# A change to a kernel

A Trainium2 kernel in raw Bass. Each change is traced through the code before it is run; then its result is given, and at the end why.

## The inputs

From the reference program:

~~~python
D_MODEL = 1024
BATCH = 1
SEQ = 256
DEPTH = 2
N_A_LAYERS = DEPTH // 2
N_B_LAYERS = DEPTH - N_A_LAYERS
PLE_DIM = 256
D_FF = 2816
EPS = 1e-6
N_SUBNORMS = 8
MLSTM_HEADS = 4
MLSTM_DV = D_MODEL // MLSTM_HEADS
MLSTM_DK = MLSTM_DV // 2
MLSTM_CHUNK = 128
MLSTM_QK_W = MLSTM_HEADS * MLSTM_DK
MLSTM_IN = 2 * MLSTM_QK_W + 2 * D_MODEL + 2 * MLSTM_HEADS
DIFF_HEAD_DIM = 64
DIFF_HEADS = D_MODEL // (2 * DIFF_HEAD_DIM)
Q_BLOCK = 128
DEPTH_2 = 1
N_HEADS = 16
HEAD_DIM = 64
ATTN_WIDTH = N_HEADS * HEAD_DIM
MOBA_BLOCK = 256
MOBA_TOPK = 3
MOBA_QBLOCK = 32
SSD_EXPAND = 2
SSD_INNER = SSD_EXPAND * D_MODEL
SSD_HEAD_DIM = 64
SSD_HEADS = SSD_INNER // SSD_HEAD_DIM
SSD_GROUPS = 8
SSD_STATE = 128
SSD_CONV = 4
SSD_CHUNK = 256
SSD_GN = SSD_GROUPS * SSD_STATE
SSD_CONV_CH = SSD_INNER + 2 * SSD_GN
PEER_HEADS = 8
PEER_NKEYS = 128
PEER_EXPERTS = PEER_NKEYS * PEER_NKEYS
PEER_QDIM = 256
PEER_TOPK = 16
PEER_TBLOCK = 128
N_BRANCH = 2
DEPTH_3 = 1
CHUNK = 64
D_RNN = 1280
def setup_inputs(seed=0):
    out = dict(first_inputs(seed))
    for name, value in second_inputs(seed + 1).items():
        if name != "x":
            out[name + "_2"] = value
    for name, value in third_inputs(seed + 2).items():
        if name != "x":
            out[name + "_3"] = value
    return out
def setup_inputs(seed=0):
    import zlib
    import numpy as np
    out = dict(_drawn_inputs(seed))
    spreads = {}
    factors = {'norm1_g_2': 6.719,
     'q_norm_g_2': 8.0,
     'k_norm_g_2': 8.0,
     'conv_b_2': 7.612,
     'd_skip_2': 28.792,
     'ssd_norm_g_2': 8.0,
     'norm2_g_2': 8.0,
     'w_peer_q_2': 3.027,
     'peer_keys1_2': 3.084,
     'peer_keys2_2': 3.102,
     'peer_u_2': 3.336,
     'peer_v_2': 3.048,
     'mix_norm_post_3': 16.594,
     'conv_a_b_3': 4.171,
     'b_rg_a_3': 64.0,
     'b_rg_x_3': 64.0,
     'b_merge_3': 64.0,
     'ffn_norm_post_3': 17.246,
     'conv_f_b_3': 26.649,
     'mix_norm_pre_3': 3.971,
     'ffn_norm_pre_3': 3.968}
    for name, (base, spread) in spreads.items():
        noise = np.random.default_rng([zlib.crc32(name.encode()), seed]).standard_normal(out[name].shape)
        drawn = base * np.exp(spread * noise) if base else spread * noise
        out[name] = jnp.asarray(drawn.astype(out[name].dtype))
    for name, factor in factors.items():
        out[name] = (out[name] * factor).astype(out[name].dtype)
    return out
~~~

## The kernel

This version passes the check below. Parts that the changes do not touch are left out, as marked.

~~~python
import math
from contextlib import ExitStack
import numpy as np
import concourse.bass as bass
from concourse import mybir
F32 = mybir.dt.float32
F32R = mybir.dt.float32r
BF16 = mybir.dt.bfloat16
U32 = mybir.dt.uint32
ALU = mybir.AluOpType
ACT = mybir.ActivationFunctionType
AX = mybir.AxisListType
# ... lines 13 to 38 left out
    def mark(self, name=None):
        self.n += self.step
        if name is not None:
            if name in self.fresh:
                raise ValueError(f"{self.sem.name}: {name} twice")
            self.fresh.add(name)
            self.at[name] = self.n
        return self.sem, self.step
    def need(self, name):
        return self.sem, self.at[name] if self.known else self.at.get(name, 0)
# ... lines 49 to 72 left out
    def wait_ge(self, sem, value):
        if value > self.seen.get(sem.name, 0):
            self.h.wait_ge(sem, value)
            self.seen[sem.name] = value
# ... lines 77 to 79 left out
        for _ in range(self.steps):
# ... lines 81 to 94 left out
    for _ in range(n):
# ... lines 96 to 179 left out
        out.append(((8, 256), d["uT"][n // 2], [(128, g * 128, 256, 8, 128) for g in range(2)]))
    at["down pr"] = len(out)
    down(d["peer_v_2"][0], 128)
    w = d["w_in_3"][0]
    features(w, 1280, 4)
    features(w, 0, 10)
    features(w, 1792, 6)
    small(d["w_fo"], 0, 1, 96)
    features(w, 2560, 8)
    features(w, 3584, 8)
    tokens(w, 4608, 1024)
    features(w, 5648, 8)
    features(d["w_proj_a_3"][0], 0, 8, KT=10)
    features(w, 6672, 8)
    features(d["w_proj_b_3"][0], 0, 8)
    at["down m3"] = len(out)
    down(d["w_out_3"][0], 8)
    gated(d["w_up_3"][0], 24, 3072)
    at["down f3"] = len(out)
    down(d["w_down_3"][0], 24)
    return out, at
def groups_of(n):
    def until(m):
        return min(max(m - FIRST_HOT, 0) * 64 // (LAST_HOT - FIRST_HOT), 64)
    return range(until(n), until(n + 1))
def hot_at(n):
    return (0,) if n == FIRST_HOT - 1 else [g for g in groups_of(n) if g]
def weighed_before(f):
    return groups_of(f).stop
BAND = [(o, i) for o in range(10) for i in range(10)
        if 128 * i < 80 * ((128 * o + 127) // 80 + 1) and 128 * i + 128 > 80 * (128 * o // 80)]
SIGNALS = [
    "vec", "var", "row_sum", "x_sum", "x_var", "xn_low", "x_turned", "hid", "ffn_lo", "out_lo",
    "prob", "part", "chan",
    "act", "square", "x_square", "xn_high", "turn_hi", "hid_hi", "out_hi", "expd", "gated", "beside",
# ... lines 215 to 221 stand in the diff
        self.nc, self.d, self.out = nc, d, out
        (self.raw, self.halves, self.AR, self.part_at, self.XX, self.XF, self.cols, self.ident,
         self.identb, self.sel, self.iota, self.mask, self.st, self.xsel, self.ps, self.spill) = mem
        self.X = (self.XX[:, 0], self.XX[:, 1])
        sem = lambda n: ctx.enter_context(nc.semaphore(n))
        self.s = {n: Signal(sem(n), marks.setdefault(n, {}), known) for n in SIGNALS}
        self.dma = {n: Signal(sem("dma_" + n), marks.setdefault(n, {}), known, 16) for n in DMAS}
        self.raw_in = [sem(f"raw{r}_in") for r in range(NRAW)]
        self.hi_made, self.lo_made, self.piece_read = sem("hi_made"), sem("lo_made"), sem("piece_read")
        self.lo_pool = sem("lo_pool")
        emptied = [sem(f"emptied{b}") for b in range(8)]
        self.main = Banks([0, 1, 2, 3], emptied)
        self.aux = Banks([4, 5, 6, 7], emptied)
        self.full, self.row_read = {}, {}
        self.chunks, self.chunk_at = weight_chunks(d)
        self.pieces = [(c, i) for c, (_, _, ps) in enumerate(self.chunks) for i in range(len(ps))]
        self.last_piece = np.cumsum([len(ps) for _, _, ps in self.chunks]).tolist()
        self.first_after = {}
        down_of, kept, aside = {}, {}, {}
        for key, n in PIECES_OUT.items():
            first = self.last_piece[self.chunk_at["down " + key] - 1]
            self.first_after[key] = end = first + n
            for m in range(first, end):
                down_of[m] = key
            for i in range(LATE[key]):
                kept[end - LATE[key] + i] = end - 1
            for i, at in enumerate(ASIDE.get(key, ())):
                aside[end - (4 if key in ("p0", "p1") else LATE[key]) + i] = at, None
            for i, at in enumerate(FOLLOW.get(key, ())):
                aside[end + 4 + i] = at, end - 1
            if key in FOLLOW:
                for i in range(4):
                    kept[end + i] = end + 3
        self.home, self.before_in_ring, last = [], [], {}
        for n in range(len(self.pieces)):
# ... lines 257 to 277 left out
        self.slot, self.loads, self.before = [], [], []
# ... lines 279 to 291 left out
        self.half = self.st[:, 0:16]
# ... lines 293 to 304 left out
    def col(self, name, i=0, w=1):
        o, _, p = COL[name]
        return self.cols[0:p, o + i:o + i + w]
# ... lines 308 to 352 left out
def tensor_engine(k):
    nc, ps, X, d = k.nc, k.ps, k.X, k.d
# ... lines 355 to 363 left out
        _, hi, lo = k.piece(n)
        return n, hi, lo
    def filled(name, ins):
        sem, by = s["mm"].mark()
# ... lines 368 to 562 left out
                else:
                    b = main.take(pe, (key, a, f))
                for g in range(2 if key == "f3" else 0):
                    n, hi, lo = weights()
                    ins = tile_mms(ps[:, b, g * 256:g * 256 + 256], n, hi, lo, X, 0, 8, True, True, ready)
                    ins.then_inc(k.piece_read, 1)
                    k.full[key, a, f] = k.piece_read, n + 1
                if second and (a, f) == ("g", 2):
                    turn_back(key, first, ((key, "g", 0), (key, "u", 0)), aux if key == "f3" else main)
                if (a, f) == ("g", 4):
                    third(key)
    def hidden(key):
        return lambda t: [s["ffn_lo"].need((key, t - t % 2))]
    def out_halves(key):
        return lambda t: [s["out_lo"].need((key, t - t % 2))]
    def ffn(key, prev, third=nothing):
        turn_half(key + ".x", prev, 0)
        second = lambda: turn_half(key + ".x", prev, 1)
        if key == "f00":
            second()
        gated(key, 22, turned_x(key + ".x"), None if key == "f00" else second, third)
        down(key, 22, k.pair(0, 22), hidden(key))
    def turn_kv(_):
        for j in range(2):
            turn_half("kv.x", "p0", j)
    def shared_kv():
        kx, ready = k.pair(16384, 8), turned_x("kv.x")
        tokens("kv.v", 1024, kx, ready)
        for j in range(2):
            turn_half("df.x", "f10", j)
        return kx, ready
    def mlstm(prev):
        turn_half("ml.x", prev, 0)
        rx = turned_x("ml.x")
        qT, kT, vx = k.ar(0, 4, 256), k.ar(1024, 4, 256), k.ar(4096, 2, 4, 257)
        row = [k.AR[0:4, 6400 + 256 * i:6656 + 256 * i] for i in range(9)]
# ... lines 599 to 605 stand in the diff
            for i, r in enumerate((a_, m_)):
                for j in range(2):
                    ins = transpose(ps[:, b, i * 8 + j * 4:i * 8 + j * 4 + 4],
                                    r[:, j * 128:(j + 1) * 128], ident[0:4, 0:4])
            filled(("ml", "cols"), ins)
            yield
            for h in range(5):
                if h < 4:
                    b = aux.take(pe, ("ml", "w", h))
                    sel = bc(ident[0:4, h:h + 1], [4, 128])
                    mm(ps[:, b, 0:256], sel, nA, start=True, stop=False)
                    mm(ps[:, b, 0:256], identb[:], mkq2, start=False, stop=True)
                    mm(ps[:, b, 256:384], sel, nA[:, 128:256], start=True, stop=False)
                    ins = mm(ps[:, b, 256:384], identb[:], mkq, start=False, stop=True)
                    filled(("ml", "w", h), ins)
                    yield
                if h:
                    n = h - 1
                    b = aux.take(pe, ("ml", "p", n))
                    pe.wait_ge(*main.gone(("ml.k", 2)))
                    mm(ps[:, b, 0:256], kT[:, n, 0:128], qT[:, n, :], start=True, stop=True)
                    ins = mm(ps[:, b, 256:384], kT[:, n, 128:256], qT[:, n, 128:256],
                             start=True, stop=True)
                    filled(("ml", "p", n), ins)
                    yield
        def values(i):
            h, j = i // 2, i % 2
            b = aux.take(pe, ("ml", "v", i))
            pe.wait_ge(*aux.gone(("ml", "p", h)))
            pe.wait_ge(*main.gone(("ml.v", 512, 1)))
            pe.wait_ge(*s["vec"].need("ml.ones"))
            for q in range(j + 1):
                po = j * 128 if q == 0 else 256
                ins = mm(ps[:, b, 0:257], Pt[:, h, po:po + 128], vx[:, q, h, :], start=q == 0, stop=q == j)
            filled(("ml", "v", i), ins)
        first = four("ml.q", X, rx, lambda: turn_half("ml.x", prev, 1))
# ... lines 642 to 686 left out
    def turn_prob(name, D, need, banks=aux):
# ... lines 688 to 782 left out
    def mix2(prev):
# ... lines 784 to 826 left out
        def dt_cols():
            for _ in range(13):
                yield
            b = aux.take(pe, ("m2", "cols"))
# ... lines 831 to 835 left out
            filled(("m2", "cols"), ins)
# ... lines 837 to 902 left out
    def peer(prev):
# ... lines 904 to 908 left out
        pe.wait_ge(*k.dma["keys_in"].need(2))
# ... lines 910 to 952 left out
    def mix3(prev):
# ... lines 954 to 960 left out
        pe.wait_ge(*k.dma["rg_in"].need(1))
# ... lines 962 to 982 left out
            pe.wait_ge(*s["vec"].need("m3.cx"))
            mm(ps[:, b, 0:384], bc(less, [96, 128]), cx, start=True, stop=False)
            for o, n, q0 in ((0, 128, 0), (128, 256, 128)):
                mm(ps[:, b, o:o + n], cx[:, 128 + q0:256 + q0], bc(sel, [96, n]), start=False, stop=False)
                mm(ps[:, b, o:o + n], identb[:], mqk2 if n == 256 else mqk, start=False, stop=False)
                ins = mm(ps[:, b, o:o + n], qT[p0:p0 + 64, h // 2, q0:q0 + 128], kT[p0:p0 + 64, h // 2, 0:n],
                         start=False, stop=n == 256)
            filled(("m3", "s", h), ins)
        pe.begin(attend("m3", score, vv, yt, E_, dT, main.gone(("m3.v", 512, 1)),
                        lambda h: aux.gone(("m3", "s", h))), 2)
        features("m3.g0", 8, X, rx)
        features("m3.pa", 8, k.pair(4096, 10), lambda c: [s["out_lo"].need(("m3.ya", c - c % 5))], KT=10)
        features("m3.g1", 8, X, rx)
        pe.finish()
        features("m3.pb", 8, k.pair(17536, 8), lambda c: [aux.gone(("m3", "y", c - c % 2))])
        down("m3", 8, k.pair(0, 8), out_halves("m3.o"))
    def ffn3(prev):
        turn_half("f3.x", prev, 0)
        gated("f3", 24, turned_x("f3.x"), lambda: turn_half("f3.x", prev, 1))
        down("f3", 24, k.pair(0, 24), hidden("f3"))
    pe.wait_ge(*s["vec"].need("constants"))
    ffn("f00", "in")
    mlstm("f00")
    ffn("f01", "ml")
    ple("p0", "f01")
    ffn("f10", "p0", turn_kv)
    kx, kv_ready = shared_kv()
    diff("f10", kx, kv_ready)
    ffn("f11", "df")
    ple("p1", "f11")
    mix2("p1")
    peer("m2")
    mix3("pr")
    ffn3("m3")
def sync_engine(k):
# ... lines 1018 to 1028 stand in the diff
            i = ROW_LOADS.index(rows[c])
            if i > 1:
                sp.wait_ge(*k.row_read[ROW_LOADS[i - 2]])
            load(k.gb(i % 2), d["rpack"][ROWS.index(ROW_NAME[rows[c]]), :].partition_broadcast(128)) \
                .then_inc(*dma[f"gb{i % 2}"].mark(rows[c]))
        r, b = k.slot[c], k.before[c]
        if b is not None:
            for need in k.chunk_halved(b):
                sp.wait_ge(*need)
            if b == k.hot_after:
                sp.wait_ge(*k.full["pr.w", 63])
        p = src.shape[0]
        a, b = shape
        load(k.raw[0:p, r, 0:a * b].rearrange("p (a b) -> p a b", b=b), src) \
            .then_inc(k.raw_in[r], 16)
    for j in range(2):
        for h in range(2):
            sp.wait_ge(*s["x_sum"].need(("f3", j, h)))
            hs = slice(h * 512, (h + 1) * 512)
            load(k.out.rearrange("b (j p) n -> p (b j) n", p=128)[:, j, hs], k.x[:, j, hs]) \
                .then_inc(*dma["stored"].mark())
    sp.wait_ge(*dma["stored"].last())
def gpsimd_engine(k):
    nc, d, dma, s = k.nc, k.d, k.dma, k.s
    gp = On(nc.gpsimd)
    load = nc.gpsimd.dma_start
    st, half = k.st, k.half
    def inverse_root(dst, src, need, name):
        gp.wait_ge(*need)
        nc.gpsimd.tensor_tensor(dst, src, half[:, 0:src.shape[1]], ALU.pow).then_inc(*s["pow"].mark(name))
    def lower(n):
        src, hi, lo = k.piece(n)
        gp.wait_ge(k.hi_made, n + 1)
        nc.gpsimd.tensor_tensor(lo, src, hi.bitcast(F32), ALU.subtract).then_inc(k.lo_pool, 1)
    def residual(key, row, more):
        def first(j):
            if row:
                inverse_root(st[:, 26 + j:27 + j], st[:, 24 + j:25 + j], s["var"].need((key, j)), (key, j))
        def second(j):
            if more:
                inverse_root(st[:, 28 + j:29 + j], st[:, 22 + j:23 + j], s["x_var"].need((key, j)),
                             (key, "x", j))
        for j in range(2):
            first(j)
            second(j)
    def normed(prev):
# ... lines 1075 to 1081 stand in the diff
        n = 2 * h
        inverse_root(cc[:, 48 + n:50 + n], cc[:, 40 + n:42 + n], s["var"].need(("ml.h", h)), ("ml.h", h))
    residual("ml", True, True)
    normed("ml")
    load(k.ar(13312, 2, 256), d["pT"][0]).then_inc(*dma["pin"].mark(0))
    residual("f01", True, True)
    residual("p0", True, True)
    residual("f10", True, True)
    normed("f10")
    load(k.ar(12288, 256), d["rpack"][ROWS.index("misc"), 0:256].partition_broadcast(128)) \
        .then_inc(*dma["lam_in"].mark("lam"))
    sm = k.ar(12544, 64)
    for h in range(8):
        inverse_root(sm[:, 32 + 2 * h:34 + 2 * h], sm[:, 8 + 2 * h:10 + 2 * h], s["var"].need(("df.h", h)),
                     ("df.h", h))
    residual("df", True, True)
    normed("df")
    load(k.ar(13312, 2, 256), d["pT"][1]).then_inc(*dma["pin"].mark(1))
    residual("f11", True, True)
    residual("p1", True, True)
    normed("p1")
    load(k.ar(10240, 384), d["kpack"][:, 512:896]).then_inc(*dma["dist_in"].mark("dist"))
    sm = k.ar(10624, 128)
    for i in range(2):
        for j in range(2):
            o = 32 * i + 16 * j
            inverse_root(sm[:, 64 + o:80 + o], sm[:, o:o + 16], s["var"].need(("m2.qk", i)), ("m2.qk", i, j))
    cc = k.ar(25088, 256)
    for g in range(8):
        n = 2 * g
        inverse_root(cc[:, 144 + n:146 + n], cc[:, 128 + n:130 + n], s["var"].need(("m2.g", g)), ("m2.g", g))
    residual("m2", False, True)
    normed("m2")
    load(k.spill, k.x).then_inc(*dma["spilled"].mark("x"))
    B0 = 88 * 256
    for j in range(2):
        load(k.ar(B0 - 2048 + 1024 * j, 8, 128), d["keys"][j]).then_inc(*dma["keys_in"].mark(j + 1))
# ... lines 1119 to 1121 left out
    ih1, ih2, gw = k.xsel[:, 0:256], k.xsel[:, 256:512], k.xsel[:, 512:768]
    gp.wait_ge(*k.aux.gone(("pr", "sel", 1)))
    for need in k.chunk_halved(k.hot_after):
# ... lines 1125 to 1134 left out
    gp.wait_ge(*dma["spilled"].need("x"))
    load(k.x, k.spill).then_inc(*dma["refilled"].mark("x"))
    residual("pr", False, True)
    normed("pr")
    for i in range(2):
        load(k.ar((17536, 20864)[i], 26, 128), d["rg"][i]).then_inc(*dma["rg_in"].mark(i))
    residual("m3", True, True)
    residual("f3", True, False)
def vector_engine(k):
    nc, ps, X, st, x, XN, d = k.nc, k.ps, k.X, k.st, k.x, k.XN, k.d
    v, main, aux, s, full = On(nc.vector), k.main, k.aux, k.s, k.full
    te = nc.vector
# ... lines 1147 to 1160 left out
    def chained(ins, name=None):
        sem, by = step.mark(name)
        ins.then_inc(sem, by)
        v.wait_ge(*step.last())
# ... lines 1165 to 1188 left out
    def residual(key, src, banks, row, factor, more, arrive, pre=nothing):
# ... lines 1190 to 1194 left out
        def weighted(j, h):
            v.wait_ge(*arrive(j))
            v.wait_ge(*k.dma[f"gb{slot}"].need(key))
# ... lines 1198 to 1202 left out
        def variance(j):
            v.wait_ge(*s["square"].need((key, j, 0)))
            v.wait_ge(*(aux.gone((key, "o", 2 * j + 1)) if banks else s["square"].need((key, j, 1))))
            te.tensor_scalar(st[:, 24 + j:25 + j], st[:, 64 + 2 * j:65 + 2 * j], st[:, 65 + 2 * j:66 + 2 * j], 1e-6 / f2,
                             ALU.add, ALU.add).then_inc(*s["var"].mark((key, j)))
        def summed(j):
            v.wait_ge(*s["pow"].need((key, j)))
            for h, hs in sides:
                v.wait_ge(*(aux.gone((key, "o", 2 * j)) if banks and h == 0 else s["row_sum"].need((key, "r", j, h))))
                te.scalar_tensor_tensor(x[:, j, hs], XN[:, j, hs], st[:, 26 + j:27 + j], x[:, j, hs], ALU.mult, ALU.add) \
                    .then_inc(*s["x_sum"].mark((key, j, h)))
        def added(j):
            for h, hs in sides:
                v.wait_ge(*arrive(j))
                if key == "pr":
                    v.wait_ge(*k.dma["refilled"].need("x"))
                te.tensor_tensor(x[:, j, hs], x[:, j, hs], src(j, h), ALU.add) \
                    .then_inc(*aux.done((key, "o", 2 * j + h)))
        def x_moment(j):
            if more:
                v.wait_ge(*s["x_square"].need((key, j)))
                te.tensor_scalar(st[:, 22 + j:23 + j], st[:, 16 + 2 * j:17 + 2 * j], st[:, 17 + 2 * j:18 + 2 * j],
                                 1e-6, ALU.add, ALU.add).then_inc(*s["x_var"].mark((key, j)))
        def x_low(j):
            if more:
                v.wait_ge(*s["pow"].need((key, "x", j)))
                te.tensor_scalar(XN[:, j, 512:1024], x[:, j, 512:1024], st[:, 28 + j:29 + j], None, ALU.mult) \
# ... lines 1230 to 1355 left out
        chained(te.tensor_scalar(t1, t0, 1.0 / 19, None, ALU.mult))
        for n in (17, 15, 13, 11, 9, 7, 5, 3):
            chained(te.scalar_tensor_tensor(t1, t1, 1.0 / n, t0, ALU.add, ALU.mult))
            if n % 4 == 1:
                yield
        chained(te.scalar_tensor_tensor(e, t1, 1.0, e, ALU.add, ALU.mult))
        chained(te.tensor_scalar(e, e, 2.0, None, ALU.mult))
    def in_three(dst, src):
        low = [slice(g, g + 32) for g in (32, 64)]
        chained(te.tensor_copy(dst, src))
        for g in low:
            chained(te.tensor_tensor(src[g], src[g], dst[g].bitcast(F32), ALU.subtract))
        for g in low:
            chained(te.tensor_copy(dst[g], src[g]))
        chained(te.tensor_tensor(src[low[1]], src[low[1]], dst[low[1]].bitcast(F32), ALU.subtract))
        chained(te.tensor_copy(dst[low[1]], src[low[1]]))
    def mlstm(prev):
        vx = k.ar(4096, 2, 4, 257)
        row = [k.AR[0:4, 6400 + 256 * i:6656 + 256 * i] for i in range(9)]
        li, lf, e, r0, r1, ones, F_, a_, A_ = row
        m_, nA = e, r0
        ym, wT, Pt = k.ar(9216, 2, 1024), k.ar(11264, 4, 384), k.ar(12800, 4, 384)
        cc, tmp, oT, ymT = k.ar(18432, 64), k.ar(18560, 8, 256), k.ar(2048, 8, 256), k.pair(14336, 8)
        def gates():
            v.wait_ge(*s["act"].need("ml.e"))
            yield
            yield from log1p(e, r0, r1)
            yield
            chained(te.scalar_tensor_tensor(lf, lf, 0.0, e, ALU.min, ALU.subtract))
            chained(te.tensor_tensor_scan(F_, ones, lf, 0.0, ALU.mult, ALU.add))
            yield
            chained(te.tensor_tensor(a_, li, F_, ALU.subtract))
            chained(te.tensor_tensor_scan(A_, a_, a_, LOW, ALU.max, ALU.max))
            yield
            te.tensor_tensor(m_, F_, A_, ALU.add)
# ... lines 1391 to 1397 stand in the diff
            te.tensor_copy(cc[:, 0:8], ps[:, b, 0:8])
            te.tensor_copy(cc[:, 8:16], ps[:, b, 8:16]).then_inc(*aux.done(("ml", "cols")))
            yield
            for h in range(5):
                if h < 4:
                    yield
                if h:
                    n = h - 1
                    v.wait_ge(*full["ml", "p", n])
                    v.wait_ge(*aux.gone(("ml", "w", n)))
                    te.tensor_tensor(Pt[:, n, :], ps[:, aux.of(("ml", "p", n)), 0:384], wT[:, n, :], ALU.mult) \
                        .then_inc(*aux.done(("ml", "p", n)))
                    yield
        def value(c, j):
            b = main.of(("ml.v", c, j))
            v.wait_ge(*full["ml.v", c, j])
            te.tensor_copy(vx[:, j, c // 256:c // 256 + 2, 0:256],
                           ps[:, b, :].rearrange("p (h v) -> p h v", v=256)).then_inc(*main.done(("ml.v", c, j)))
        def divide(i):
            h, j = i // 2, i % 2
            n, b = i, aux.of(("ml", "v", i))
            v.wait_ge(*s["act"].need(("ml.abs", i)))
            v.wait_ge(*s["act"].need("ml.em"))
            chained(te.tensor_tensor(cc[:, 24 + n:25 + n], cc[:, 24 + n:25 + n],
                                     cc[:, 16 + j * 4 + h:17 + j * 4 + h], ALU.max))
            chained(te.reciprocal(cc[:, 32 + n:33 + n], cc[:, 24 + n:25 + n]))
            te.tensor_scalar(ym[:, j, h * 256:(h + 1) * 256], ps[:, b, 0:256], cc[:, 32 + n:33 + n], None,
                             ALU.mult).then_inc(*aux.done(("ml", "v", i)))
            if j:
                v.wait_ge(*s["square"].need(("ml.sq", i)))
                te.tensor_scalar(cc[:, 39 + n:41 + n], cc[:, 39 + n:41 + n], 1.0 / 256, 1e-6,
                                 ALU.mult, ALU.add).then_inc(*s["var"].mark(("ml.h", h)))
        def normal(i):
            h, j = i // 2, i % 2
            v.wait_ge(*s["pow"].need(("ml.h", h)))
# ... lines 1433 to 1435 left out
        for _ in range(4):
# ... lines 1437 to 1489 left out
        for _ in range(8):
# ... lines 1491 to 1506 left out
    def negative_max(so, src, need):
        v.wait_ge(*need)
        for j in range(2):
            ins = te.tensor_reduce(st[:, so + 2 + j:so + 3 + j], src(j), AX.X, ALU.max, negate=True)
# ... lines 1511 to 1514 left out
    def diff(prev):
# ... lines 1516 to 1519 left out
        v.wait_ge(*k.dma["lam_in"].need("lam"))
        chained(te.tensor_tensor(lam[:, 0:3:2, :], lam[:, 0:3:2, :], lam[:, 1:4:2, :], ALU.mult))
        te.tensor_reduce(sm[:, 0:2], lam[:, 0:3:2, :], AX.X, ALU.add).then_inc(*step.mark("df.lam"))
# ... lines 1523 to 1531 left out
        def mix(h):
# ... lines 1533 to 1535 left out
            chained(te.reciprocal(st[:, so:so + 2], st[:, so + 4:so + 6]))
            chained(te.reciprocal(st[:, so + 6:so + 8], st[:, so + 10:so + 12]))
            chained(te.tensor_scalar(st[:, so + 6:so + 8], st[:, so + 6:so + 8], sm[:, 4:5], None, ALU.mult))
            a0, a1, D = (E[:, h % 2, c, :] for c in range(3))
            tiles = (slice(0, 128), slice(128, 384))
            for j, o in enumerate(tiles):
                ins = te.tensor_scalar(a1[:, o], a1[:, o], st[:, so + 6 + j:so + 7 + j], None, ALU.mult)
            chained(ins)
            for j, o in enumerate(tiles):
                ins = te.scalar_tensor_tensor(D[:, o], a0[:, o], st[:, so + j:so + 1 + j], a1[:, o],
# ... lines 1546 to 1558 left out
        def normal(h):
            hs = slice(h * 128, (h + 1) * 128)
            v.wait_ge(*s["pow"].need(("df.h", h)))
# ... lines 1562 to 1600 left out
    def attend(key, score, yt, yT, dT, expd):
        def values(h):
# ... lines 1603 to 1606 left out
            chained(te.reciprocal(st[:, so:so + 2], st[:, so + 4:so + 6]))
            v.wait_ge(*full[key, "v", h])
            for j in range(2):
                ins = te.tensor_scalar(yt[:, j, hs], ps[:, b, j * 64:j * 64 + 64], st[:, so + j:so + j + 1], None,
# ... lines 1611 to 1620 left out
    def mix2(prev):
# ... lines 1622 to 1632 left out
        def qk_norm():
            for i in range(2):
                for j in range(2):
                    v.wait_ge(*s["square"].need(("m2.qk", i, j)))
                    te.tensor_reduce(sm[:, i * 32 + j * 16:i * 32 + j * 16 + 16],
                                     XN[:, j, :].rearrange("p (h e) -> p h e", e=64), AX.X, ALU.add) \
# ... lines 1639 to 1647 left out
            for i, z in enumerate((qt, kt)):
# ... lines 1649 to 1651 left out
                for j in range(2):
                    v.wait_ge(*s["pow"].need(("m2.qk", i, 1)))
# ... lines 1654 to 1673 left out
        def score(h):
# ... lines 1675 to 1677 left out
            v.wait_ge(*k.dma["dist_in"].need("dist"))
# ... lines 1679 to 1708 left out
        def dt_rows():
# ... lines 1710 to 1728 left out
            b = aux.of(("m2", "cols"))
            v.wait_ge(*full["m2", "cols"])
            te.tensor_copy(cc[:, 0:64], ps[:, b, 0:64])
            te.tensor_scalar(cc[:, 64:128], ps[:, b, 64:128], -1.0, None, ALU.mult) \
                .then_inc(*aux.done(("m2", "cols")))
# ... lines 1734 to 1764 left out
        def sums(g):
            gs = slice(g * 256, g * 256 + 256)
            v.wait_ge(*full["m2", "ssm", g])
            v.wait_ge(*k.dma[f"gb{ROW_LOADS.index('misc') % 2}"].need("misc"))
# ... lines 1769 to 1780 left out
        def scale(g):
            gs = slice(g * 256, g * 256 + 256)
            v.wait_ge(*s["pow"].need(("m2.g", g)))
# ... lines 1784 to 1826 left out
    def peer(prev):
# ... lines 1828 to 1861 left out
        def select():
# ... lines 1863 to 1869 left out
            for j in range(2):
                v.wait_ge(*k.dma["spilled"].need("x"))
# ... lines 1872 to 1884 left out
            for j in range(2):
                for sd in range(2):
# ... lines 1887 to 1895 left out
                    chained(te.tensor_reduce(sel[:, sd, j], e3, AX.X, ALU.add))
                    yield 2048
            for j in range(2):
                chained(te.tensor_copy(st[:, 64:72], sv[:, j, :, 0]))
                yield 8
                chained(te.tensor_tensor(sv[:, j], sv[:, j], bc(st[:, 64:72].unsqueeze(2), [128, 8, 16]),
# ... lines 1902 to 1905 left out
            chained(te.tensor_reduce(st[:, 64:80], svn, AX.X, ALU.add))
            yield 256
            chained(te.reciprocal(st[:, 80:96], st[:, 64:80]))
            yield 16
            te.tensor_tensor(sel[:, 2].rearrange("p j (h k) -> p (j h) k", k=16), svn,
                             bc(st[:, 80:96].unsqueeze(2), [128, 16, 16]), ALU.mult).then_inc(*step.mark("pr.sel"))
            yield 256
        seT = k.xsel[:]
        ih1, gw = seT[:, 0:256], seT[:, 512:768]
        OA, _ = k.hot()
# ... lines 1916 to 1973 left out
        for _ in log1p(lm[0], lm[1], lm[2]):
# ... lines 1975 to 1990 left out
        for _ in range(4):
# ... lines 1992 to 2059 left out
        for _ in cum_rows():
# ... lines 2061 to 2114 left out
        def product(f):
            m = u[:, f // 2 % 2]
            v.wait_ge(*s["hid"].need(("f3", f)))
            v.wait_ge(*banks_of(f).gone(("f3", "u", f)))
            te.tensor_tensor(hb[:, f // 2 % 2], m[:, 0:2, :], m[:, 2:4, :], ALU.mult) \
                .then_inc(*s["part"].mark(("f3.h", f)))
        def low(f):
            v.wait_ge(*s["hid_hi"].need(("f3", f)))
            low_half(hT[1][:, f:f + 2, :], hb[:, f // 2 % 2], hT[0][:, f:f + 2, :]) \
                .then_inc(*s["ffn_lo"].mark(("f3", f)))
        hT = k.pair(0, 24)
        for f in range(0, 28, 2):
            if f < 24:
                for _ in range(2 if f == 2 else 4):
                    weights()
            if f == 0:
                split("f3")
                weights()
                weights()
            if f >= 24:
                low_to(v.cur + 4 + (f - 24) // 2)
            if f >= 4:
                low(f - 4)
            if 2 <= f < 26:
                product(f - 2)
            if f < 24:
                taps(f)
        down("f3", 24, True, 1.0, more=False)
    mst = k.ar(0, 256)
    te.memset(half, -0.5)
    v.wait_ge(*k.dma["const"].need("all"))
    te.tensor_copy(k.identb[:], k.ident[:])
    for g in (0, 32, 64):
        te.tensor_copy(k.sel[g:g + 32, 0:32], k.ident[g:g + 32, g:g + 32])
        te.tensor_scalar(k.sel[g:g + 32, 32:48], k.ident[g:g + 32, g:g + 16], -1.0, None, ALU.mult)
# ... lines 2150 to 2161 stand in the diff
        return lambda c: col("ng", (l * 4 + 2 * i) * 8 + c)
    into = {
        "in": turned_x("f00.x", X, gain(0, 0)),
        "f00": turned_x("ml.x", X, lambda c: col("ng", 8 + c)),
        "ml": turned_x("f01.x", X, gain(0, 1)),
        "f01": turned_x("p0.x", X, lambda c: col("ng", 3 * 8 + c)),
        "p0": turned_x("f10.x", X, gain(1, 0)),
        "f10": nothing,
        "df": turned_x("f11.x", X, gain(1, 1)),
        "f11": turned_x("p1.x", X, lambda c: col("ng", 7 * 8 + c)),
        "p1": turned_x("m2.x", X, lambda c: col("n1", c)),
        "m2": turned_x("pr.x", X, lambda c: col("n2", c)),
        "pr": turned_x("m3.x", X, lambda c: col("mp", c)),
        "m3": turned_x("f3.x", X, lambda c: col("fp", c)),
    }
    for j in range(2):
        into["in"](j)
    low_to(3)
    ffn("f00")
    mlstm("f00")
    ffn("f01", between=ple_input(0))
    ple(0, "f01")
    kv = turned_x("kv.x", k.pair(16384, 8), lambda c: col("kv", c))
    ffn("f10", third=lambda: [kv(j) for j in range(2)])
    shared_kv()
    diff("f10")
    ffn("f11", between=ple_input(1))
    ple(1, "f11")
    mix2("p1")
    peer("m2")
    mix3("pr")
    ffn3("m3")
def scalar_engine(k):
    nc, ps, X, st, x, XN, d = k.nc, k.ps, k.X, k.st, k.x, k.XN, k.d
    a, main, aux, s, full = On(nc.scalar), k.main, k.aux, k.s, k.full
# ... lines 2197 to 2231 left out
    def residual(key, src, banks, row, factor, more, arrive, pre=nothing, mid=nothing):
        sides = [(h, slice(h * 512, (h + 1) * 512)) for h in range(2)]
        unread = [k.xsel[:].bitcast(BF16)[:, i * 512:(i + 1) * 512] for i in range(3)]
        enter = into[key] if more else nothing
        def square(j, h):
            if row:
# ... lines 2238 to 2242 left out
                act(unread[(2 * j + h) % 3], src(j, h), ACT.Square, scale=1 / (32 * factor),
                    accum_out=st[:, 64 + 2 * j + h:65 + 2 * j + h]) \
                    .then_inc(*(aux.done((key, "o", 2 * j + 1)) if banks and h else s["square"].mark((key, j, h))))
        def x_square(j):
            for h, hs in sides if more else ():
                a.wait_ge(*(s["x_sum"].need((key, j, h)) if row else aux.gone((key, "o", 2 * j + h))))
                ins = act(XN[:, j, hs], x[:, j, hs], ACT.Square, scale=1 / 32,
                          accum_out=st[:, 16 + 2 * j + h:17 + 2 * j + h])
                if h:
                    ins.then_inc(*s["x_square"].mark((key, j)))
        def x_high(j):
            if more:
                a.wait_ge(*s["pow"].need((key, "x", j)))
                act(XN[:, j, 0:512], x[:, j, 0:512], ACT.Copy, scale=st[:, 28 + j:29 + j]) \
# ... lines 2257 to 2262 left out
        x_square(0)
# ... lines 2264 to 2279 left out
        x_square(1)
# ... lines 2281 to 2344 left out
                weights()
            beside("g", f)
            if f == 4:
                third()
            weights()
            weights()
            if f == 0 and key != "f00":
                split(key)
                weights()
                weights()
            if f:
                high(f - 2)
            beside("u", f)
            if in_two(f):
                for g in range(2):
                    a.wait_ge(*k.wide_banks(f).gone((key, "g", f + g)))
                act(sg[:, f // 2 % 2], sg[:, f // 2 % 2], ACT.Silu).then_inc(*s["gated"].mark((key, f)))
            else:
                a.wait_ge(*full[key, "g", f])
                act(sg[:, f // 2 % 2], two(main.of((key, "g", f))), ACT.Silu).then_inc(*main.done((key, "g", f)))
        high(20)
        if between:
            between()
        down(key, 22, True, 0.5, mid=mid)
    def exp_neg_abs(dst, src, name):
        act(dst, src, ACT.Abs).then_inc(*s["act"].mark())
        a.wait_ge(*s["act"].last())
        act(dst, dst, ACT.Exp, scale=-1.0).then_inc(*s["act"].mark(name))
    def mlstm(prev):
        qT, kT, oT = k.ar(0, 4, 256), k.ar(1024, 4, 256), k.ar(2048, 8, 256)
        row = [k.AR[0:4, 6400 + 256 * i:6656 + 256 * i] for i in range(9)]
        lf, e = row[1], row[2]
        ym, wT = k.ar(9216, 2, 1024), k.ar(11264, 4, 384)
        cc, tmp, ymT = k.ar(18432, 64), k.ar(18560, 8, 256), k.pair(14336, 8)
        def gates():
            a.wait_ge(*main.gone(("ml", "small")))
# ... lines 2381 to 2387 stand in the diff
            yield
            for h in range(5):
                if h < 4:
                    b = aux.of(("ml", "w", h))
                    a.wait_ge(*full["ml", "w", h])
                    act(wT[:, h, 0:256], ps[:, b, 0:256], ACT.Exp, bias=cc[:, h:h + 1])
                    act(wT[:, h, 256:384], ps[:, b, 256:384], ACT.Exp, bias=cc[:, 4 + h:5 + h]) \
                        .then_inc(*aux.done(("ml", "w", h)))
                    yield
                if h:
                    yield
        def values(i):
            a.wait_ge(*full["ml", "v", i])
            act(cc[:, 24 + i:25 + i], ps[:, aux.of(("ml", "v", i)), 256:257], ACT.Abs) \
                .then_inc(*s["act"].mark(("ml.abs", i)))
        def divide(i):
            h, j = i // 2, i % 2
            hs = slice(h * 256, (h + 1) * 256)
            a.wait_ge(*aux.gone(("ml", "v", i)))
            act(XN[:, j, hs], ym[:, j, hs], ACT.Square, accum_out=cc[:, 40 + i:41 + i]) \
                .then_inc(*s["square"].mark(("ml.sq", i)))
        for _ in range(4):
            weights()
        split("ml.q")
        weights()
        for f in (0, 2):
            out_of("ml.q", qT)(f)
        a.begin(gates(), 4)
        features(out_of("ml.k", kT, scale=128 ** -0.5), "ml.k", 4)
        a.finish()
        a.begin(decays(), 2)
        tokens(lambda c, j: None, 1024)
        a.finish()
        def high_y(c):
            a.wait_ge(*main.gone(("ml.y", c)))
            act(ymT[0][:, c:c + 2, :], tmp[:, c:c + 2, :], ACT.Copy).then_inc(*s["out_hi"].mark(("ml", c)))
        a.begin(later(6, heads(8, (values, divide, nothing, nothing))), 6)
        features(out_of("ml.o", oT, ACT.Sigmoid), "ml.o", 6)
        high_y(0)
        high_y(2)
        features(out_of("ml.o", oT, ACT.Sigmoid), "ml.o", 8, first=6)
# ... lines 2429 to 2432 left out
    def ple_input(l):
        def high():
            a.wait_ge(*k.dma["pin"].need(l))
# ... lines 2436 to 2439 left out
    def ple(l, prev):
# ... lines 2441 to 2444 left out
        def gate(c, j):
# ... lines 2446 to 2448 left out
            act(gt[:, j, :], ps[:, main.of((key + ".g", c, j)), :], ACT.Sigmoid) \
                .then_inc(*main.done((key + ".g", c, j)))
        for _ in range(8):
# ... lines 2452 to 2466 left out
    def exponents(so, src, o, need):
        a.wait_ge(*need)
        for j in range(2):
            ins = act(o(j), src(j), ACT.Exp, bias=st[:, so + 2 + j:so + 3 + j],
                      accum_out=st[:, so + 4 + j:so + 5 + j])
# ... lines 2472 to 2542 left out
    def mix2(prev):
# ... lines 2544 to 2572 left out
        act(k.ar(23552, 2048), k.ar(23552, 2048), ACT.Sigmoid).then_inc(*s["gated"].mark("m2.ga"))
# ... lines 2574 to 2617 left out
        def decay(h):
            b, L = aux.of(("m2", "L", h)), L_[:, h % 8, :]
            a.wait_ge(*full["m2", "L", h])
            a.wait_ge(*aux.gone(("m2", "cols")))
# ... lines 2622 to 2655 left out
        act(k.ar(15360, 2048), k.ar(15360, 2048), ACT.Sigmoid).then_inc(*s["gated"].mark("m2.gb"))
# ... lines 2657 to 2661 left out
    def peer(prev):
# ... lines 2663 to 2673 left out
        _, OB = k.hot()
        ih2 = k.xsel[:, 256:512]
# ... lines 2676 to 2723 left out
    def mix3(prev):
# ... lines 2725 to 2735 left out
        for _ in range(4):
# ... lines 2737 to 2751 left out
        for f in range(0, 10, 2):
            for i in range(2):
                b = main.of(("m3.rg", f, i))
                a.wait_ge(*full["m3.rg", f, i])
                for g in range(2):
                    ins = act((rr, ii)[i][:, f + g, :], ps[:, b, g * 256:g * 256 + 256], ACT.Sigmoid,
# ... lines 2758 to 2803 left out
        def merge_gate(i):
            def evac(f):
# ... lines 2806 to 2808 left out
                for q in range(2):
                    ins = act(gt[i][:, f + q, :], ps[:, b, q * 256:q * 256 + 256], ACT.Sigmoid,
# ... lines 2811 to 2824 left out
    def ffn3(prev):
        def banks_of(f):
            return main if f else aux
        u, hb, hT = k.ar(12288, 2, 4, 256), k.ar(14336, 2, 2, 256), k.pair(0, 24)
        def taps(f):
            m = u[:, f // 2 % 2]
            a.wait_ge(*full["f3", "u", f])
            if f >= 4:
                a.wait_ge(*s["part"].need(("f3.h", f - 4)))
            for q in range(4):
                c = q // 2 * 24 + f + q % 2
                ins = act(m[:, q, :], ps[:, banks_of(f).of(("f3", "gu"[q // 2], f)), q % 2 * 256:q % 2 * 256 + 256],
                          ACT.Identity, scale=col("fw", 2 * 48 + c), bias=col("fb", c))
            ins.then_inc(*s["turn_hi"].mark(("f3.u", f)))
        def gate(f):
            m = u[:, f // 2 % 2]
            a.wait_ge(*banks_of(f).gone(("f3", "u", f)))
            a.wait_ge(*banks_of(f).gone(("f3", "g", f)))
            act(m[:, 0:2, :], m[:, 0:2, :], ACT.Gelu_apprx_tanh).then_inc(*s["hid"].mark(("f3", f)))
        def high(f):
            a.wait_ge(*s["part"].need(("f3.h", f)))
            act(hT[0][:, f:f + 2, :], hb[:, f // 2 % 2], ACT.Copy).then_inc(*s["hid_hi"].mark(("f3", f)))
        for f in range(0, 28, 2):
            if f < 24:
                for _ in range(2 if f == 2 else 4):
                    weights()
            if f == 0:
                split("f3")
                weights()
                weights()
            if f == 26:
                high_to(a.cur + 6)
            if f >= 4:
                high(f - 4)
            if f == 24:
                high_to(a.cur + 5)
            if 2 <= f < 26:
                gate(f - 2)
# ... lines 2863 to 2876 stand in the diff
    into = {
        "in": turned_x("f00.x", X, gain(0, 0)),
        "f00": turned_x("ml.x", X, lambda c: col("ng", 8 + c)),
        "ml": turned_x("f01.x", X, gain(0, 1)),
        "f01": turned_x("p0.x", X, lambda c: col("ng", 3 * 8 + c)),
        "p0": turned_x("f10.x", X, gain(1, 0)),
        "f10": nothing,
        "df": turned_x("f11.x", X, gain(1, 1)),
        "f11": turned_x("p1.x", X, lambda c: col("ng", 7 * 8 + c)),
        "p1": turned_x("m2.x", X, lambda c: col("n1", c)),
        "m2": turned_x("pr.x", X, lambda c: col("n2", c)),
        "pr": turned_x("m3.x", X, lambda c: col("mp", c)),
        "m3": turned_x("f3.x", X, lambda c: col("fp", c)),
    }
    for j in range(2):
        into["in"](j)
        high_to(3 * j)
# ... lines 2894 to 2899 stand in the diff
    ple(0, "f01")
    kv = turned_x("kv.x", k.pair(16384, 8), lambda c: col("kv", c))
    ffn("f10", third=lambda: [kv(j) for j in range(2)])
    shared_kv()
    diff("f10")
    ffn("f11", between=ple_input(1), mid=lambda c: both_out(1, c))
    ple(1, "f11")
    mix2("p1")
    peer("m2")
    mix3("pr")
    ffn3("m3")
def program(nc, d, out, ctx, marks, known):
    k = Program(nc, d, out, memory(nc, ctx), ctx, marks, known)
    with nc.Block() as block:
        @block.tensor
        def _(_):
            tensor_engine(k)
        @block.vector
        def _(_):
            vector_engine(k)
        @block.scalar
        def _(_):
            scalar_engine(k)
        @block.gpsimd
        def _(_):
            gpsimd_engine(k)
        @block.sync
        def _(_):
            sync_engine(k)
def memory(nc, ctx):
    def sb(name, shape, dt=F32):
        return ctx.enter_context(nc.sbuf_tensor(name, shape, dt))
    raw = sb("raw", [128, NRAW, RAW])
    halves = sb("halves", [128, NPIECE, 2, PIECE], F32R)
    at = nc.sbuf_base + -nc.sbuf_base % 32
    AR = sb("AR", [128, 32768])
# ... lines 2936 to 2945 left out
    return (raw, halves, AR, part_at, XX[:], XF, sb("cols", [128, NCOL]),
            sb("ident", [128, 128]), sb("identb", [128, 128], BF16), sb("sel", [128, 48], F32R), sb("iota", [128, 128]),
            sb("mask", [128, 384], BF16), sb("st", [128, 96]), sb("xsel", [128, 768]),
# ... lines 2949 to 3022 left out
~~~

## The check

Each version is built for the chip and then run in the instruction-level simulator with its race detector on. The run must end, and the outputs must be finite and agree with the reference within bounds. A version can fail by a data race, a semaphore race, a deadlock, NaN or inf, wrong values, a read of memory that it has not written, or a refusal by the build. The simulator fills memory that was never written with NaN and refuses most reads of bytes that still belong to an earlier tile. The race detector takes semaphore waits and drains, with what follows from them, as order. Queue order serves between TensorE's matmuls and transposes, except in the row-tile case below; on another engine it does not order a compute instruction's write after an earlier compute instruction's read, whatever the distance. It also counts as data races, when nothing orders them, two engines on one PSUM bank and 32-partition quadrant, reads included; two matmuls from different row tiles of one tiling mode into one bank and quadrant; and two Pool instructions in which different Q7 cores both read or both write the same 16 partitions, the cores being counted from each operand's start partition. A wait on an engine's compute instruction covers its earlier compute instructions. Most reads of SBUF or PSUM bytes last written under another tensor's name are refused, padding included.

## Change 1, to the kernel above

~~~diff
--- before.py
+++ after.py
@@ -215,7 +215,7 @@
     "pow", "pool",
     "mm",
 ]
-DMAS = ["const", "x_in", "pin", "lam_in", "dist_in", "keys_in", "spilled", "refilled", "rg_in",
+DMAS = ["const", "x_in0", "x_in1", "pin", "lam_in", "dist_in", "keys_in", "spilled", "refilled", "rg_in",
         "stored", "gb0", "gb1"]
 class Program:
     def __init__(self, nc, d, out, mem, ctx, marks, known):
@@ -599,7 +599,7 @@
         a_, m_, nA = row[7], row[2], row[3]
         ym, Pt = k.ar(9216, 2, 1024), k.ar(12800, 4, 384)
         def decays():
-            for _ in range(4):
+            for _ in range(6):
                 yield
             b = aux.take(pe, ("ml", "cols"))
             pe.wait_ge(*s["vec"].need("ml.rows"))
@@ -1018,11 +1018,12 @@
     nc, d, dma, s = k.nc, k.d, k.dma, k.s
     sp = On(nc.sync)
     load = nc.sync.dma_start
+    for j in range(2):
+        load(k.x[:, j], d["x"].rearrange("b (j p) n -> p (b j) n", p=128)[:, j]).then_inc(*dma[f"x_in{j}"].mark(j))
     load(k.cols[:], d["cpack"]).then_inc(*dma["const"].mark())
     load(k.ident[:], d["kpack"][:, 0:128]).then_inc(*dma["const"].mark())
     load(k.iota[:], d["kpack"][:, 128:256]).then_inc(*dma["const"].mark())
     load(k.ar(0, 256), d["kpack"][:, 256:512]).then_inc(*dma["const"].mark("all"))
-    load(k.x, d["x"].rearrange("b (j p) n -> p (b j) n", p=128)).then_inc(*dma["x_in"].mark("x"))
     rows = {k.chunk_at["misc" if key == "misc" else "down " + key]: key for key in ROW_LOADS}
     for c, (shape, src, _) in enumerate(k.chunks):
         if c in rows:
@@ -1075,7 +1076,8 @@
         for j in range(2):
             gp.wait_ge(*s["xn_low"].need((prev, j)))
             gp.wait_ge(*s["xn_high"].need((prev, j)))
-    inverse_root(st[:, 28:30], st[:, 26:28], s["x_var"].need("in"), "in")
+    for j in range(2):
+        inverse_root(st[:, 28 + j:29 + j], st[:, 26 + j:27 + j], s["x_var"].need(("in", j)), ("in", j))
     residual("f00", True, True)
     cc = k.ar(18432, 64)
     for h in range(4):
@@ -1391,7 +1393,7 @@
             te.tensor_scalar(nA, A_, -1.0, None, ALU.mult).then_inc(*step.mark("ml.rows"))
         def decays():
             yield from gates()
-            for _ in range(2):
+            for _ in range(4):
                 yield
             b = aux.of(("ml", "cols"))
             v.wait_ge(*full["ml", "cols"])
@@ -2150,12 +2152,13 @@
     te.memset(k.mask[:, 128:256], 0.0)
     te.tensor_copy(k.mask[:, 256:384], mst[:, 0:128])
     te.tensor_copy(k.mask[:, 0:128], mst[:, 128:256]).then_inc(*step.mark("constants"))
-    v.wait_ge(*s["x_square"].need("in"))
-    chained(te.tensor_reduce(st[:, 26:28], st[:, 16:20].rearrange("p (j h) -> p j h", h=2), AX.X, ALU.add))
-    te.tensor_scalar(st[:, 26:28], st[:, 26:28], 1.0 / 1024, 1e-6, ALU.mult, ALU.add) \
-        .then_inc(*s["x_var"].mark("in"))
-    v.wait_ge(*s["pow"].need("in"))
     for j in range(2):
+        v.wait_ge(*s["x_square"].need(("in", j)))
+        chained(te.tensor_tensor(st[:, 26 + j:27 + j], st[:, 16 + 2 * j:17 + 2 * j], st[:, 17 + 2 * j:18 + 2 * j], ALU.add))
+        te.tensor_scalar(st[:, 26 + j:27 + j], st[:, 26 + j:27 + j], 1.0 / 1024, 1e-6, ALU.mult, ALU.add) \
+            .then_inc(*s["x_var"].mark(("in", j)))
+    for j in range(2):
+        v.wait_ge(*s["pow"].need(("in", j)))
         te.tensor_scalar(XN[:, j, 512:1024], x[:, j, 512:1024], st[:, 28 + j:29 + j], None, ALU.mult) \
             .then_inc(*s["xn_low"].mark(("in", j)))
     def gain(l, i):
@@ -2381,7 +2384,7 @@
             exp_neg_abs(e, lf, "ml.e")
             yield
         def decays():
-            for _ in range(4):
+            for _ in range(6):
                 yield
             a.wait_ge(*aux.gone(("ml", "cols")))
             act(cc[:, 16:24], cc[:, 8:16], ACT.Exp, scale=-1.0).then_inc(*s["act"].mark("ml.em"))
@@ -2863,14 +2866,14 @@
             if f < 24:
                 taps(f)
         down("f3", 24, True, 1.0, more=False)
-    a.wait_ge(*k.dma["x_in"].need("x"))
     for j in range(2):
+        a.wait_ge(*k.dma[f"x_in{j}"].need(j))
         for h in range(2):
             ins = act(XN[:, j, h * 512:(h + 1) * 512], x[:, j, h * 512:(h + 1) * 512], ACT.Square,
                       accum_out=st[:, 16 + 2 * j + h:17 + 2 * j + h])
-    ins.then_inc(*s["x_square"].mark("in"))
-    a.wait_ge(*s["pow"].need("in"))
+        ins.then_inc(*s["x_square"].mark(("in", j)))
     for j in range(2):
+        a.wait_ge(*s["pow"].need(("in", j)))
         act(XN[:, j, 0:512], x[:, j, 0:512], ACT.Copy, scale=st[:, 28 + j:29 + j]).then_inc(*s["xn_high"].mark(("in", j)))
     def gain(l, i):
         return lambda c: col("ng", (l * 4 + 2 * i) * 8 + c)
@@ -2894,6 +2897,8 @@
     def both_out(l, c):
         for j in range(2):
             ple_out(l, c, j)
+        if c == 0:
+            act(k.st[:, 90:91], k.cols[:, 0:1], ACT.Sigmoid)
     ffn("f00")
     mlstm("f00")
     ffn("f01", between=ple_input(0), mid=lambda c: both_out(0, c))
~~~

### Trace

1. The hunks, in order.
   - `DMAS`: `x_in` becomes `x_in0` and `x_in1`.
   - TensorE `decays`: 4 opening yields become 6, ahead of `aux.take(pe, ("ml", "cols"))`.
   - `sync_engine`: the single load of `k.x` becomes two, `k.x[:, j]`, placed ahead of the four const loads.
   - `gpsimd_engine`: one power over `st[:, 28:30]` becomes two, on columns 28+j from 26+j.
   - VectorE `decays`: 2 yields after `gates()` become 4.
   - VectorE prologue: a `tensor_reduce` over st 16:20 becomes one `tensor_tensor` add per j, with per-j `x_square`, `x_var` and `pow` names.
   - ScalarE `decays`: 4 yields become 6.
   - ScalarE prologue: waits and marks per j.
   - `both_out`: at c == 0, a Sigmoid from `k.cols[:, 0:1]` into `k.st[:, 90:91]`.

2. Names and counts of the DMA signals. `Signal(sem("dma_" + n), ..., 16)` is built for each entry of `DMAS`, so both new names exist. `dma[f"x_in{j}"].mark(j)` gives each semaphore exactly one increment of 16, with value 16 under name j. ScalarE waits with `need(j)`, so 16 on its own semaphore. The Trainium skill's DMA page warns that two DMAs in flight on one semaphore can satisfy each other's partial waits. Here each transfer owns its semaphore, so 16 means all of that half. The const semaphore still gets four increments and `"all"` is 64, the total; the wait on it asks for every one. No printed line still names `x_in`.

3. Shapes of the loads. The source `"b (j p) n -> p (b j) n"` with b = 1, j = 2, p = 128 gives [128, 2, 1024]; `[:, j]` gives [128, 1024]. The destination `k.x[:, j]` is the same shape, with partitions in dim 0. Together j = 0 and 1 cover all 256 rows. The final store slices the same two views with `[:, j, hs]`. Moving the loads to the head of the queue places nothing before them that touches `k.x`.

4. ScalarE prologue by hand. j = 0: wait `x_in0` ≥ 16; Square of x[:, 0, 0:512] into XN[:, 0, 0:512] with the sum in st 16; Square of the other half with the sum in st 17; that second instruction increments `x_square` under ("in", 0). j = 1: wait `x_in1` ≥ 16, sums in st 18 and 19, increment under ("in", 1). Is `ins` the right instruction after the dedent change? The `then_inc` now stands inside the j loop and outside the h loop, so it lands on h = 1. A wait on it covers the h = 0 square too, so both sums are covered.

5. VectorE prologue by hand. j = 0: wait `x_square` ("in", 0); add st 16 and st 17 into st 26; `chained` waits for completion; then st 26 is scaled in place by 1/1024 plus 1e-6 and increments `x_var` ("in", 0). j = 1: st 18 + st 19 into st 27, likewise. The old reduce summed the pairs (16,17) and (18,19) into 26 and 27, so the values agree. Does the j = 0 work collide with ScalarE still writing st 18 and 19? The columns differ. The operands are [128, 1] F32 in SBUF, both starting at partition 0, which satisfies the two-input quadrant rule on the Trainium skill's VectorE page.

6. GpSimd. j = 0: wait `x_var` ("in", 0), then `tensor_tensor(st[:, 28:29], st[:, 26:27], half[:, 0:1], ALU.pow)` increments `pow` ("in", 0). j = 1 uses columns 27 and 29. Who orders `half`? `te.memset(half, -0.5)` precedes the `x_var` increment on VectorE, and waiting on that increment covers it. Both Pool instructions start at partition 0, so each Q7 core keeps its own 16 partitions.

7. Consumers and cycles in the prologue. VectorE then waits `pow` ("in", j) and writes XN[:, j, 512:1024] from x and st 28+j. The earlier ScalarE Square wrote those XN bytes, and read that x half; the chain Square → `x_square` → `x_var` → `pow` → VectorE orders both, and through ScalarE's wait it also orders the DMA of x. ScalarE's Copy into XN[:, j, 0:512] waits for the same `pow`, so its own earlier Square is ordered too. For a hang: ScalarE issues both pairs of squares before any `pow` wait, VectorE makes both `x_var` before any `pow` wait, and GpSimd only waits for `x_var`. No cycle. Names ("in", 0) and ("in", 1) are marked once on each signal; `residual` is never given key "in" in the printed lines.

8. The `decays` shift. Could the engines now meet in a different order and wait on each other? TensorE yields 6 times, waits for `ml.rows`, transposes into the cols bank, yields, and goes on with w and p. VectorE runs `gates`, yields 4 instead of 2, waits for `full["ml", "cols"]`, evacuates. ScalarE yields 6, waits for `aux.gone(("ml", "cols"))`. Each gains exactly 2 yields, so at equal strides their relative position stays. ScalarE's stride is `a.begin(decays(), 2)`: the extra two are one step, and `a.finish()` drains what remains. The TensorE and VectorE `begin` lines for this window are left out, so their strides cannot be tabled. The delay on TensorE gives VectorE more time before `ml.rows` is wanted, and the aux order cols, w0, w1, p0, ... inside the generator is unchanged.

9. Does the shift drop a data wait? PSUM, `cc` and `wT` accesses stay behind `full["ml", "cols"]`, `aux.gone(("ml", "cols"))`, `full["ml", "w", h]` and `aux.gone(("ml", "w", n))`. Later `values` waits for `aux.gone(("ml", "p", h))`. Those waits stand in the stages whatever the yield counts, so a hang is the likeliest effect left. A residual risk is one engine holding back weight pieces while waiting; the equal shift speaks against it.

10. The added Sigmoid. Source `k.cols[:, 0:1]` is loaded whole by the first const DMA; TensorE began only after `"constants"`, which follows VectorE's const wait, and ScalarE has long consumed TensorE results by `f01`, so the read is ordered. Destination st column 90 is inside the 96 columns. Is it someone's live data? The printed residual columns are 16 to 29 and 64 to 67. `peer` writes st 80:96 and reads it, but this comes after `f11`, with many VectorE waits on later ScalarE instructions between, so it overwrites the scratch in order. The `so` offsets of the softmax columns are left out; `diff` lies between the two Sigmoids and its VectorE work is followed by the `df` residual that ScalarE waits on, while ("f01", "f11") down phases hold no softmax. The result of the Sigmoid is read by nobody, so values are unaffected.

11. Weighing. The prologue split closes at every edge, the new semaphores are single-use, and the sums are the same. The riskiest new access is VectorE's write of XN[:, j, 512:1024] over ScalarE's Square output, closed by `v.wait_ge(*s["pow"].need(("in", j)))`. The remaining doubt is the unseen strides of `decays`, a possible hang with no printed support. The forecast is a pass.

Verdict before the run: it passes the check (chance of passing: 88 in 100).

### Result

The version passed the check. It also gave the right result on a Trainium2 chip.

## Why change 1 passed

A near version failed with a semaphore race:

~~~text
SemaphoreRace: Activation (I-26796) waits for semaphore $127 dma_x_in >= 16, which can be met by SP (I-31953) (incremented it to 16) and also by SP (I-31954) (incremented it to 32): on hardware the wait may pass after either.
~~~

From that version to this one:

~~~diff
--- before.py
+++ after.py
@@ -216,5 +216,5 @@
     "mm",
 ]
-DMAS = ["const", "x_in", "pin", "lam_in", "dist_in", "keys_in", "spilled", "refilled", "rg_in",
+DMAS = ["const", "x_in0", "x_in1", "pin", "lam_in", "dist_in", "keys_in", "spilled", "refilled", "rg_in",
         "stored", "gb0", "gb1"]
 class Program:
@@ -1020,5 +1020,5 @@
     load = nc.sync.dma_start
     for j in range(2):
-        load(k.x[:, j], d["x"].rearrange("b (j p) n -> p (b j) n", p=128)[:, j]).then_inc(*dma["x_in"].mark(j))
+        load(k.x[:, j], d["x"].rearrange("b (j p) n -> p (b j) n", p=128)[:, j]).then_inc(*dma[f"x_in{j}"].mark(j))
     load(k.cols[:], d["cpack"]).then_inc(*dma["const"].mark())
     load(k.ident[:], d["kpack"][:, 0:128]).then_inc(*dma["const"].mark())
@@ -2868,5 +2868,5 @@
         down("f3", 24, True, 1.0, more=False)
     for j in range(2):
-        a.wait_ge(*k.dma["x_in"].need(j))
+        a.wait_ge(*k.dma[f"x_in{j}"].need(j))
         for h in range(2):
             ins = act(XN[:, j, h * 512:(h + 1) * 512], x[:, j, h * 512:(h + 1) * 512], ACT.Square,
@@ -2899,5 +2899,5 @@
             ple_out(l, c, j)
         if c == 0:
-            act(k.xsel[:, 0:1], k.cols[:, 0:1], ACT.Sigmoid)
+            act(k.st[:, 90:91], k.cols[:, 0:1], ACT.Sigmoid)
     ffn("f00")
     mlstm("f00")
~~~

The easiest place to break was the split load of `k.x`. ScalarE now starts its squares on half 0 while half 1 may still be in flight.

What keeps it right is `.then_inc(*dma[f"x_in{j}"].mark(j))` with `a.wait_ge(*k.dma[f"x_in{j}"].need(j))`. Each semaphore receives one increment of 16, so its wait for 16 has only one possible source.

The near version put both loads on one `x_in`, which went to 16 and then 32. Its message says the Activation wait for `dma_x_in >= 16` can be met by SP I-31953 (to 16) and also by SP I-31954 (to 32). The two instructions and the wait are named there; that they are the two half loads of `k.x` follows from the differing lines.

The Trainium skill's DMA page gives the same rule: two DMAs in flight on one semaphore can fill each other's count before the earlier one has landed, so each in-flight slot needs its own semaphore. On a chip the near version could square stale bytes of half 0; that was not run.

Behind the load, per-half `x_square`, `x_var` and `pow` marks order each half's add, power and scaling. The four const loads still share a semaphore, but the wait there is for all 64.

The trace in hindsight. The forecast was right. Step 2 decided it: one increment of 16 per semaphore, with the DMA page's warning about a shared one.

Step 10 is loose in "The printed residual columns are 16 to 29 and 64 to 67": the printed lines use 16 to 19, 22 to 29 and 64 to 67, not 20 or 21.

Step 11 is wrong to call VectorE's write of `XN[:, j, 512:1024]` the riskiest new access: the diff leaves that line unchanged and only splits the wait before it, while the near version failed at the split load.

Step 8 rested on left-out `begin` lines of TensorE and VectorE. Step 10 rested on left-out softmax offsets and on unseen waits before `peer`'s use of st 80:96. The result settles both doubts for this version: the shifted yields did not hang, and writing st column 90 caused no reported race or wrong value.

To carry over. When one DMA is split into parts that are waited for separately, check that each part in flight has its own semaphore, or that the wait is for the full total of all of them, or that each increment the wait does not count is ordered after the wait or after the increments it counts.
